# A change to a kernel

A Trainium2 kernel in raw Bass. Each change is traced through the code before it is run; then its result is given, and at the end why.

## The inputs

From the reference program:

~~~python
D_MODEL = 2048
BATCH = 1
SEQ = 256
DEPTH = 1
CTX_LEN = 256
GRID_W = 64
A_HEADS = 8
A_DK = 128
A_DV = 128
A_WIDTH = A_HEADS * A_DK
B_WIDTH = 1024
CONV_W = 3
D_FF = 5632
CHUNK = 64
EPS = 1e-6
REC_COLS = 4 * A_WIDTH
IN_COLS = REC_COLS + A_WIDTH + 3 * B_WIDTH + 2 * D_MODEL
N_META = 16
BLOCK_Q = 128
SB_HEADS = 8
SB_HEAD_DIM = 128
SB_WIDTH = SB_HEADS * SB_HEAD_DIM
DIFF_HEADS = 8
DIFF_QK_DIM = 64
DIFF_V_DIM = 2 * DIFF_QK_DIM
DIFF_QK_WIDTH = DIFF_HEADS * 2 * DIFF_QK_DIM
DIFF_WIDTH = DIFF_HEADS * DIFF_V_DIM
MIX_WIDTH = SB_WIDTH + DIFF_WIDTH
IN_SIZES = (SB_WIDTH, SB_WIDTH, SB_WIDTH, SB_WIDTH,
            DIFF_QK_WIDTH, DIFF_QK_WIDTH, DIFF_WIDTH, DIFF_WIDTH)
IN_WIDTH = 4 * SB_WIDTH + 2 * DIFF_QK_WIDTH + 2 * DIFF_WIDTH
ROPE_THETA = 500000.0
ROT_DIM = DIFF_QK_DIM // 4
RMS_EPS = 1e-6
SUBLN_EPS = 1e-5
_drawn_inputs = setup_inputs
def setup_inputs(seed=0):
    out = dict(first_inputs(seed))
    for name, value in second_inputs(seed + 1).items():
        if name != "x":
            out[name + "_2"] = value
    return out
def setup_inputs(seed=0):
    import zlib
    import numpy as np
    out = dict(_drawn_inputs(seed))
    spreads = {}
    factors = {'ctx': 8.0,
     'c_ctx': 8.0,
     'norm1_g': 6.082,
     'lb_raw': 8.0,
     'a_norm_g': 8.0,
     'norm2_g': 8.0,
     'ffn_db': 8.0,
     'norm_w_2': 3.953,
     'q_norm_w_2': 8.0,
     'k_norm_w_2': 7.693,
     'lambda_q1_2': 4.045,
     'lambda_k1_2': 2.941,
     'subln_w_2': 8.0}
    for name, (base, spread) in spreads.items():
        noise = np.random.default_rng([zlib.crc32(name.encode()), seed]).standard_normal(out[name].shape)
        drawn = base * np.exp(spread * noise) if base else spread * noise
        out[name] = __import__('jax').numpy.asarray(drawn.astype(out[name].dtype))
    for name, factor in factors.items():
        out[name] = (out[name] * factor).astype(out[name].dtype)
    return out
~~~

## The kernel

This version passes the check below. Parts that the changes do not touch are left out, as marked.

~~~python
from contextlib import ExitStack
import numpy as np
import concourse.bass as bass
from concourse import mybir
F32 = mybir.dt.float32
F32R = mybir.dt.float32r
U32 = mybir.dt.uint32
ACT = mybir.ActivationFunctionType
ALU = mybir.AluOpType
AX = mybir.AxisListType
P = 128
D = 2048
KD = D // P
T = 256
HEADS = 8
# ... lines 16 to 21 left out
LAM_INIT = 0.8 - 0.6
LEVELS = 8
NEG = -1e30
DT = 11
# ... lines 26 to 35 stand in the diff
    ("proj", 4, "ssss"),
]
UNIT0, PROD0 = {}, {}
_u = _s = 0
# ... lines 40 to 43 left out
ROWS1 = PROD0["rec"]
# ... lines 45 to 48 left out
for _n, _w in [("norm1", KD), ("norm2", KD), ("final", KD), ("norm_2", KD), ("bmod", 6 * KD), ("lb", 32),
# ... lines 50 to 68 left out
class Chain:
    def __init__(self, eng, sem):
        self.eng, self.sem, self.base, self.n, self.start = eng, sem, 0, 0, 0
# ... lines 72 to 77 left out
    def link(self, ins):
        self.n += 1
        ins.then_inc(self.sem, 1)
        self.eng.wait_ge(self.sem, self.start + self.n)
    def mark(self, ins):
        self.n += 1
        ins.then_inc(self.sem, 1)
    def wait(self):
        self.eng.wait_ge(self.sem, self.start + self.n)
    def wait_but_last(self):
        self.eng.wait_ge(self.sem, self.start + self.n - 1)
# ... lines 89 to 91 left out
def build(nc, xct, metat, crow, vec, con1, con2, wts, wdown, park, outt):
    ctx = ExitStack()
    with ctx:
        base = 16512
        def at(name, kb, shape, dt=F32):
            return nc.alloc_sbuf_tensor_at(name, shape, dt, offset=base + int(kb * 1024))
        def sem(name):
            return ctx.enter_context(nc.semaphore(name))
# ... lines 100 to 102 left out
        HX = at("hx", 64, [P, 4, KD, T], F32R)
# ... lines 104 to 110 left out
        ROW = at("row", 182, [P, 4, P])
        FG = at("fg", 144, [P, 2, HEADS, T])
        VT = at("vt", 160, [P, 2, HEADS * P])
        ST = at("st", 168, [P, 2, HEADS, P])
        QF = at("qf", 176, [P, HEADS, T])
        MRG = at("mrg", 144, [P, 2, KD, T], F32R)
# ... lines 117 to 121 left out
        MIX = at("mix", 130, [P, 2, 2 * HEADS, T], F32R)
# ... lines 123 to 126 left out
        MODV = at("modv", cbase + 2.75, [P, 6 * KD, 2])
# ... lines 128 to 132 left out
        SMALL = at("small", cbase + 4.5, [P, 32])
# ... lines 134 to 136 left out
        KDT = at("kdt", 138, [P, 4, P])
        VS = at("vs", 140, [P, 2, T])
        VCT = at("vct", 142, [P, 2, P])
# ... lines 140 to 145 stand in the diff
        QK = at("qk", 135, [P, 4, T])
        QLA = at("qla", 139, [P, 2, 2, T])
        KS = at("ks", 143, [P, T])
        TT1 = at("tt1", 184, [P, 3, P])
        QLB = at("qlb", 185.5, [P, 1, 2, T])
# ... lines 151 to 156 left out
        UP = at("up", 195.5, [P, T + 8])
        SCB = at("scb", cbase + 4.625, [P, T])
        GA = at("ga", 184, [P, T])
        GB = at("gb", 185, [P, T])
        M1 = at("m1", 186, [P, T])
        M2 = at("m2", 187, [P, T])
# ... lines 163 to 205 left out
        ATS = at("ats", b0 + 18.25, [P, 24])
        OUTS = at("outs", 80, [P, KD, T])
        ACC = ctx.enter_context(nc.psum_tensor("acc", [P, 4, 512], F32))
        AUX = ctx.enter_context(nc.psum_tensor("aux", [P, 4, 512], F32))
        raw_full = [sem(f"raw_full{i}") for i in range(4)]
        hi_half, lo_half = sem("hi_half"), sem("lo_half")
        mm_half = sem("mm_half")
        bank_free = sem("bank_free")
# ... lines 214 to 220 stand in the diff
        n1_ready, h1_aff, hx_ready = sem("n1_ready"), sem("h1_aff"), sem("hx_ready")
        gate_sig = sem("gate_sig")
        kd_ready = sem("kd_ready")
        kd_tr, kdt_ready, v_tr, vt_ready, s_mm, s_ready = (
            sem(n) for n in ("kd_tr", "kdt_ready", "v_tr", "vt_ready", "s_mm", "s_ready"))
        hd_init, hd_ones, ql_ready, ks_ready, qs_ready, tile_mm, tile_read = (
            sem(n) for n in ("hd_init", "hd_ones", "ql_ready", "ks_ready", "qs_ready", "tile_mm", "tile_read"))
        o_mm, o_rstd, on_ready, on_tr, ya_ready = (sem(n) for n in ("o_mm", "o_rstd", "on_ready", "on_tr", "ya_ready"))
        yb_ready, mrg_ready = sem("yb_ready"), sem("mrg_ready")
        in_x1, x1_chunk, sq2_done, ss2_mm, rs2_done, n2_ready, h2_aff, hx2_ready, x1_out, zero_set = (
            sem(n) for n in ("in_x1", "x1_chunk", "sq2_done", "ss2_mm", "rs2_done", "n2_ready", "h2_aff",
                             "hx2_ready", "x1_out", "zero_set"))
        a_copied, cv_ready, cv_sig, s_hidden = sem("a_copied"), sem("cv_ready"), sem("cv_sig"), sem("s_hidden")
        in_x1b, x2_chunk, sq3_done, ss3_mm, rs3_done = (
            sem(n) for n in ("in_x1b", "x2_chunk", "sq3_done", "ss3_mm", "rs3_done"))
        xf_ready, sqm_done, ssm_mm, ms4_done, rs4_done, u2_ready = (
            sem(n) for n in ("xf_ready", "sqm_done", "ssm_mm", "ms4_done", "rs4_done", "u2_ready"))
        at_const, lam_mm, lam_exp, lam_ready, lam_prod = (
            sem(n) for n in ("at_const", "lam_mm", "lam_exp", "lam_ready", "lam_prod"))
        d_sq, d_ms, d_rstd, d_norm, d_rot, d_rope, dv_tr, dvt_ready = (
            sem(n) for n in ("d_sq", "d_ms", "d_rstd", "d_norm", "d_rot", "d_rope", "dv_tr", "dvt_ready"))
        d_sc, d_max, d_exp, d_w, d_wtr, d_wt, d_av, d_osq, d_oms, d_orstd = (
            sem(n) for n in ("d_sc", "d_max", "d_exp", "d_w", "d_wtr", "d_wt", "d_av", "d_osq", "d_oms", "d_orstd"))
        b_v, bv_tr, svt_ready, b_z, b_zs, b_ln, b_sp, b_tail, b_arg, b_a, b_av = (
            sem(n) for n in ("b_v", "bv_tr", "svt_ready", "b_z", "b_zs", "b_ln", "b_sp", "b_tail", "b_arg", "b_a", "b_av"))
        mix_ready = sem("mix_ready")
        out_done = sem("out_done")
        def vc(name, j=0, n=1):
            o = VCOLS[name][0] + j
            return VEC[:, o:o + n]
        def vcd(name, j):
            return VEC[:, bass.ds(VCOLS[name][0] + j, 1)]
# ... lines 253 to 258 left out
        def unit(ph, i, p):
            L = len(KINDS[ph])
            return UNIT0[ph] + i * L + p, UNIT0[ph] // 4 + i * (L // 4) + p // 4
        def prod_index(ph, i, p):
            k = KINDS[ph]
            n = p - k[:p].count("m")
            return PROD0[ph] + i * (len(k) - k.count("m")) + n
        def used(ph, i, p):
            return 2 * (unit(ph, i, p)[0] - UNIT0["rec"])
# ... lines 268 to 271 left out
        def _(sp):
            def load(ph, i, p, first=False):
                u, u4 = unit(ph, i, p)
# ... lines 275 to 277 left out
                else:
                    sp.wait_ge(lo_half, used(ph, i, p) - 6)
                if ph == "down":
                    src = wdown[bass.ds(u - UNIT0[ph], 1)].rearrange("a p t n -> (a p) t n")
                    sp.dma_start(RAW[:, p % 4, 0:DT, :], src).then_inc(raw_full[p % 4], 16)
                else:
                    w = u if UNIT0[ph] < UNIT0["down"] else u - 64
                    src = wts[bass.ds(w, 1)].rearrange("a p t n -> (a p) t n")
                    sp.dma_start(RAW[:, p % 4, :, :], src).then_inc(raw_full[p % 4], 16)
# ... lines 287 to 291 left out
            sp.dma_start(CROW[:], crow.broadcast_to([P, D])).then_inc(in_crow, 16)
# ... lines 293 to 295 left out
            for p in range(len(KINDS["rec"])):
                load("rec", 0, p, p < 4)
            with sp.Fori(1, ITERS["rec"]) as i:
                for p in range(len(KINDS["rec"])):
                    load("rec", i, p)
            for ph, iters, kinds in PHASES[2:4]:
                with sp.Fori(0, iters) as i:
                    for p in range(len(kinds)):
                        load(ph, i, p)
# ... lines 305 to 311 stand in the diff
                    load("up", i, p)
            with sp.Fori(0, ITERS["down"]) as i:
                for p in range(8):
# ... lines 315 to 317 left out
                    load("attn", i, p)
            with sp.Fori(0, ITERS["proj"]) as i:
                for p in range(4):
# ... lines 321 to 332 stand in the diff
            pool.wait_ge(mm_half, 2 * PROD0["down"])
            pool.dma_start(XF[:], park).then_inc(in_x1b, 16)
            pool.dma_start(METT[:], metat.rearrange("(k p) t -> p k t", p=P)).then_inc(in_meta, 16)
            pool.wait_ge(mm_half, 2 * PROD0["attn"])
            pool.dma_start(CON2[:], con2).then_inc(in_con2, 16)
            with pool.Fori(0, ITERS["proj"]) as i:
                for p in range(4):
                    pool.wait_ge(bank_free, prod_index("proj", i, p) + 1)
                    dst = outt[bass.ds(4 * i + p, 1)].rearrange("a p t -> (a p) t")
                    pool.dma_start(dst, OUTS[:, bass.ds(4 * i + p, 1), :].rearrange("p a t -> p (a t)")).then_inc(out_done, 16)
# ... lines 343 to 345 left out
        def _(act):
# ... lines 347 to 350 left out
            def hi(ph, i, p):
                L = len(KINDS[ph])
                if p < L and KINDS[ph][p] == "m":
                    return
                q, slot = prod_index(ph, i, p), prod_index(ph, 0, p) % 2
                act.wait_ge(raw_full[p % 4], 16 * (unit(ph, i, p)[1] + 1))
                for h, (a, b) in enumerate(halves(ph) if p < L else ((0, 8), (8, 16))):
                    need = 2 if ph == "down" and p == L else h + 1
                    act.wait_ge(mm_half, 2 * (q - 2) + need)
                    A.activation(HI[:, slot, a:b, :], RAW[:, p % 4, a:b, :], ACT.Copy).then_inc(hi_half, 1)
            def done(ph, i, p):
                act.wait_ge(mm_half, 2 * prod_index(ph, i, p) + 2)
            act.wait_ge(in_vec, 16)
            A.activation(CS[:], VEC[:, VCOLS["c"][0]:VCOLS["c"][0] + 2 * KD].rearrange("p (k s) -> p k s", s=2),
                         ACT.Sigmoid).then_inc(c_sig, 1)
# ... lines 366 to 375 left out
            act.wait_ge(in_crow, 16)
            A.activation(CGATE[:], CROW[:], ACT.Sigmoid).then_inc(crow_sig, 1)
# ... lines 378 to 382 left out
            with act.Fori(0, ITERS["mod1"]) as i:
                for p in (0, 1):
                    j = 2 * i + p
                    act.wait_ge(n1_ready, j + 1)
                    for s in range(2):
                        ins = A.activation(HN1[:, s, :], N1[:, s, :], ACT.Identity,
                                           bias=MODV[:, bass.ds(j, 1), s:s + 1].rearrange("p a b -> p (a b)"),
                                           scale=AM1[:, bass.ds(j, 1), s:s + 1].rearrange("p a b -> p (a b)"))
                    ins.then_inc(h1_aff, 1)
# ... lines 392 to 406 stand in the diff
                A.activation(ST[:, :, bass.ds(i, 1), :].rearrange("p s a d -> p s (a d)"),
                             AUX[:, 2, 0:2 * P].rearrange("p (s d) -> p s d", s=2), ACT.Copy).then_inc(s_ready, 1)
            GSIG = 3 * HEADS
            def mix_norm(i):
                act.wait_ge(o_mm, 1 + i + 1)
                for t in range(2):
                    ins = A.activation(ON[:, t, :], AUX[:, 3, t * P:(t + 1) * P], ACT.Square,
                                       accum_out=SMALL[:, 4 + t:5 + t])
# ... lines 415 to 418 left out
            def mix_head(i, peeled):
                f = FG[:, :, bass.ds(i, 1), :].rearrange("p d a t -> p d (a t)")
                qf = QF[:, bass.ds(i, 1), :].rearrange("p a t -> p (a t)")
# ... lines 422 to 430 left out
                hi("mix", i, 1)
                hi("mix", i, 2)
                if not peeled:
                    mix_norm(i - 1)
                done("mix", i, 0)
                act.wait_ge(bank_free, prod_index("mix", i, 0))
                A.activation(SGG[:], ACC[:, 0, 0:T], ACT.Sigmoid).then_inc(gate_sig, 1)
                hi("mix", i, 3)
                hi("mix", i, 4)
# ... lines 440 to 444 left out
            mix_norm(HEADS - 1)
            ch.straight()
            act.wait_ge(ya_ready, 1 + HEADS)
# ... lines 448 to 466 stand in the diff
            act.wait_ge(ss2_mm, 1 + KD + 1)
            ch.link(A.activation(RS2[:], AUX[:, 0, 0:T], ACT.Ln, bias=SMALL[:, 0:1]))
            A.activation(RS2[:], RS2[:], ACT.Exp, scale=-0.5).then_inc(rs2_done, 1)
            ch.straight()
            for g in range(4):
                act.wait_ge(n2_ready, g + 1)
                for k in range(4):
                    j = 4 * g + k
                    ins = A.activation(N2[:, 4 * (g % 2) + k, :], N2[:, 4 * (g % 2) + k, :], ACT.Identity, bias=MODV[:, 48 + j, 0:1],
                                       scale=AM2[:, j:j + 1])
                ins.then_inc(h2_aff, 1)
            with act.Fori(0, ITERS["up"]) as i:
                for jj in range(2):
                    hi("up", i, 2 * jj + 1)
                    done("up", i, 2 * jj)
# ... lines 482 to 484 left out
                    A.activation(AT[:, 1:5, 1:GRID + 1], ACC[:, 2 * jj, 0:T].rearrange("p (r c) -> p r c", c=GRID), ACT.Copy)
                    A.activation(CV[:], ACC[:, 2 * jj, 0:T], ACT.Identity, scale=vcd("dw", 4 * FF + j),
                                 bias=vcd("db", j)).then_inc(a_copied, 1)
                    hi("up", i, 2 * jj + 2)
# ... lines 489 to 491 left out
            with act.Fori(0, ITERS["down"]) as i:
                for jj in range(2):
                    for q in range(4):
                        hi("down", i, 4 * jj + q + 1)
                    act.wait_ge(bank_free, prod_index("down", i, 4 * jj + 3) + 1)
                    act.wait_ge(ss3_mm, 1 + 2 * i + jj)
                    x = XF[:, bass.ds(2 * i + jj, 1), :].rearrange("p a t -> p (a t)")
# ... lines 499 to 514 left out
            with act.Fori(0, ITERS["attn"]) as i:
# ... lines 516 to 528 left out
                for c in range(2):
                    for t, (a, b) in enumerate(((0, P + NMETA), (P + NMETA, P + NMETA + TA))):
                        ins = A.activation(SS[:, c, a:b], SS[:, c, a:b], ACT.Exp,
                                           bias=ATS[:, 2 * t + c:2 * t + c + 1],
                                           accum_out=ATS[:, 4 + 2 * t + c:5 + 2 * t + c])
# ... lines 534 to 552 left out
                for g, p in ((0, 6), (1, 7)):
                    done("attn", i, p)
                    A.activation((GSB, GDF)[g][:], ACC[:, p % 4, 0:T], ACT.Sigmoid).then_inc(gate_sig, 1)
# ... lines 556 to 562 left out
        def _(pe):
# ... lines 564 to 567 left out
            def prod(ph, i, p, xh, xl, out, groups=None, bank_wait=None, between=None,
                     inputs=None):
                q, slot = prod_index(ph, i, p), prod_index(ph, 0, p) % 2
                if bank_wait is None:
                    pe.wait_ge(bank_free, q - 3)
                elif bank_wait is not False:
                    pe.wait_ge(bank_free, bank_wait)
                n = halves(ph)[1][1]
                for h, (a, b) in enumerate(halves(ph)):
                    if h and between:
                        between()
                    pe.wait_ge(lo_half, used(ph, i, p) + h + 1)
                    for k in range(a, b):
                        if inputs and k % 4 == 0:
                            pe.wait_ge(inputs, k // 4 + 1)
                        first, last = groups(k) if groups else (k == 0, k == n - 1)
                        o = out(k)
                        mm(o, HI[:, slot, k, :], xh(k), start=first, stop=False)
                        mm(o, HI[:, slot, k, :], xl(k), start=False, stop=False)
                        ins = mm(o, LO[:, slot, k, :], xh(k), start=False, stop=last)
                    ins.then_inc(mm_half, 1)
            def turn(i, p):
                pe.wait_ge(bank_free, unit("mod1", i, p)[0] + 1)
                mm(AUX[:, (p + 1) % 4, 0:2], ROW[0:2, p, :], c1("ident")[0:2, 0:2], start=True, stop=True).then_inc(col_mm, 1)
            def rows(i, p, first=False):
                u, u4 = unit("mod1", i, p)
                pe.wait_ge(raw_full[p], 16 * (u4 + 1))
                if not first:
                    pe.wait_ge(bank_free, u - 3)
                for k in range(KD):
                    ins = mm(ACC[0:2, p, 0:P], CS[:, k, :], RAW[:, p, k, :], start=k == 0, stop=k == KD - 1)
# ... lines 599 to 621 left out
                        turn(i, p - 1)
                turn(i, 3)
            pe.wait_ge(hx_ready, KD)
# ... lines 625 to 631 stand in the diff
                    for d in range(2):
# ... lines 633 to 645 stand in the diff
                pe.wait_ge(s_ready, 1 + i)
                for d in range(2):
                    for t in range(2):
                        ins = mm(AUX[:, 2, d * P:(d + 1) * P], KDT[:, 2 * d + t, :], VCT[:, t, :], start=t == 0, stop=t == 1)
                ins.then_inc(s_mm, 1)
            pe.wait_ge(s_ready, 1 + HEADS)
# ... lines 652 to 662 left out
            def mix_same(i):
                pe.wait_ge(ks_ready, i + 1)
                pe.wait_ge(ya_ready, i)
# ... lines 666 to 668 left out
            def mix_outputs(i):
# ... lines 670 to 672 left out
                for t in range(2):
                    o = AUX[:, 3, t * P:(t + 1) * P]
                    for s in range(2):
                        mm(o, SC[:, s, t * P:(t + 1) * P], VT[:, s, bass.ds(i * P, P)], start=s == 0, stop=False)
# ... lines 677 to 687 left out
            def mix_head(i, peeled):
                xh, xl = (lambda k: HX[:, 0, k, :]), (lambda k: HX[:, 1, k, :])
                prod("mix", i, 0, xh, xl, lambda k: ACC[:, 0, 0:T], between=None if peeled else lambda: mix_level(i - 1, 7))
# ... lines 691 to 694 left out
                prod("mix", i, 1, xh, xl, lambda k: ACC[:, 1, 0:T], between=lambda: mix_level(i, 1))
# ... lines 696 to 698 left out
                prod("mix", i, 2, xh, xl, lambda k: ACC[:, 2, 0:T], between=lambda: mix_level(i, 3))
                mix_level(i, 4)
                prod("mix", i, 3, xh, xl, lambda k: ACC[:, 3, 0:T], between=lambda: mix_level(i, 5))
# ... lines 702 to 705 left out
            mix_level(HEADS - 1, 7)
            mix_outputs(HEADS - 1)
            mix_turn(HEADS - 1, True)
            pe.wait_ge(ya_ready, 1 + HEADS)
            pe.wait_ge(yb_ready, HEADS)
# ... lines 711 to 721 stand in the diff
            with pe.Fori(0, ITERS["out"]) as i:
                def squares(n):
# ... lines 724 to 730 stand in the diff
            with pe.Fori(0, ITERS["up"]) as i:
                for p in range(4):
                    prod("up", i, p, lambda k: HX[:, 0, k, :], lambda k: HX[:, 1, k, :], lambda k: ACC[:, p, 0:T],
# ... lines 734 to 737 left out
            with pe.Fori(0, ITERS["down"]) as i:
# ... lines 739 to 744 left out
                for jj in range(2):
                    for q in range(4):
                        p = 4 * jj + q
                        u = prod_index("down", i, p)
                        if jj == 0:
                            pe.wait_ge(s_hidden, 1 + DT * (q + 1))
                        prod("down", i, p, lambda k: SH[:, DT * q + k, :], lambda k: SL[:, DT * q + k, :],
                             lambda k: ACC[:, jj, 0:T], lambda k: (q == 0 and k == 0, q == 3 and k == DT - 1),
# ... lines 753 to 768 left out
            with pe.Fori(0, ITERS["attn"]) as i:
# ... lines 770 to 785 left out
                pe.wait_ge(bank_free, prod_index("attn", i, 2) + 1)
# ... lines 787 to 816 left out
                pe.wait_ge(bank_free, prod_index("attn", i, 5) + 1)
# ... lines 818 to 834 left out
            pe.wait_ge(mix_ready, 1 + 2 * HEADS)
            with pe.Fori(0, ITERS["proj"]) as i:
                for p in range(4):
                    prod("proj", i, p, lambda k: MIX[:, 0, k, :], lambda k: MIX[:, 1, k, :], lambda k: ACC[:, p, 0:T])
        @block.vector
        def _(dve):
            V = nc.vector
            for one in (vt_ready, ya_ready, s_hidden, mix_ready):
# ... lines 843 to 845 left out
            def lo(ph, i, p, only=(0, 1)):
                L = len(KINDS[ph])
                if p < L and KINDS[ph][p] == "m":
                    return
                s, slot = prod_index(ph, i, p) - ROWS1, prod_index(ph, 0, p) % 2
                for h in only:
                    a, b = (halves(ph) if p < L else ((0, 8), (8, 16)))[h]
                    dve.wait_ge(hi_half, 2 * s + h + 1)
                    V.tensor_tensor(LO[:, slot, a:b, :], RAW[:, p % 4, a:b, :], HI[:, slot, a:b, :].bitcast(F32),
# ... lines 855 to 865 stand in the diff
                ins = V.tensor_tensor(dst_lo, src, dst_hi.bitcast(F32), ALU.subtract)
                return ins
            V.memset(SMALL[:], 0.0)
            V.memset(ONESR[:], 1.0 / D)
# ... lines 870 to 875 left out
            r0, r1 = vc("lb", 0, 16), vc("lb", 16, 16)
# ... lines 877 to 880 left out
            V.tensor_tensor(CS[:], CS[:], vc("c", 0, 2 * KD).rearrange("p (k s) -> p k s", s=2), ALU.mult).then_inc(c_silu, 1)
            dve.wait_ge(lb_exp, 1)
            link(V.tensor_tensor(LBV[:, 2, :], LBV[:, 0, :], LBV[:, 1, :], ALU.add))
            link(V.reciprocal(LBV[:, 2, :], LBV[:, 2, :]))
            link(V.tensor_tensor(LBV[:, 0, :], LBV[:, 0, :], LBV[:, 2, :], ALU.mult))
            link(V.tensor_scalar(LBV[:, 1, :], LBV[:, 0, :], -1.0, 1.0, ALU.mult, ALU.add))
            def rows(i, p):
                done("mod1", i, p)
                V.tensor_copy(ROW[0:2, p, :], ACC[0:2, p, 0:P]).then_inc(bank_free, 1)
            def mod1(i, peeled):
                for b in range(2):
# ... lines 892 to 895 left out
                    V.tensor_scalar(MODV[:, bass.ds(j, 1), :].rearrange("p a b -> p (a b)"), AUX[:, 2 * b + 1, 0:2],
                                    vcd("bmod", j), None, ALU.add)
                    dve.wait_ge(col_mm, 4 * i + 2 * b + 2)
                    link(V.tensor_scalar(SMALL[:, 12:14], AUX[:, (2 * b + 2) % 4, 0:2], vcd("bmod", KD + j), 1.0,
                                         ALU.add, ALU.add))
                    am = AM1[:, bass.ds(j, 1), :].rearrange("p a s -> p (a s)")
# ... lines 902 to 904 left out
                    V.tensor_tensor(N1[:], XC[:, :, bass.ds(j, 1), :].rearrange("p s a t -> p s (a t)"), RS1[:],
                                    ALU.mult).then_inc(n1_ready, 1)
                    dve.wait_ge(h1_aff, 1 + j + 1)
                    hh = HX[:, 0:3:2, bass.ds(j, 1), :].rearrange("p s a t -> p s (a t)")
                    hl = HX[:, 1:4:2, bass.ds(j, 1), :].rearrange("p s a t -> p s (a t)")
# ... lines 910 to 913 left out
            for g in range(4):
                dve.wait_ge(sq1_done, g + 1)
                q = SQ1[:, g % 2]
                link(V.tensor_tensor(q[:, 0:2], q[:, 0:2], q[:, 2:4], ALU.add))
                ins = V.tensor_tensor(SS1[:] if g == 0 else q[:, 0], q[:, 0], q[:, 1], ALU.add)
                if g > 0:
                    link(ins)
                    ins = V.tensor_tensor(SS1[:], SS1[:], q[:, 0], ALU.add)
# ... lines 922 to 928 stand in the diff
                ch.enter(i - 1, CHAIN["v_mod1"])
                mod1(i, False)
            ch.leave(ITERS["mod1"] - 1, "v_mod1")
            lo("rec", 0, 0)
            with dve.Fori(0, ITERS["rec"]) as i:
                ch.enter(i, CHAIN["v_rec"])
                def head(t, d):
                    return t[:, d, bass.ds(i, 1), :].rearrange("p a t -> p (a t)")
                def gate(d):
                    dve.wait_ge(gate_sig, 3 * i + d + 1)
                    l0 = LBV[:, 0, bass.ds(HEADS * d + i, 1)]
# ... lines 940 to 955 stand in the diff
                mark(V.tensor_tensor_scan(EXC[:, 0, 0:T - 1][:, ::-1], FC[:, 0, 1:T][:, ::-1], ONE[:, 0:T - 1], 1.0,
                                          ALU.mult, ALU.mult))
# ... lines 958 to 976 stand in the diff
            ch.leave(ITERS["rec"], "v_rec")
            GSIG = 3 * HEADS
            link(V.memset(UP[:], 0.0))
            ch.straight()
            dve.wait_ge(vt_ready, 1 + HEADS)
# ... lines 982 to 988 stand in the diff
                mark(V.tensor_scalar(ON[:, 0, :], AUX[:, 3, 0:P], SMALL[:, 10:11], None, ALU.mult))
                V.tensor_scalar(ON[:, 1, :], AUX[:, 3, P:T], SMALL[:, 11:12], None, ALU.mult).then_inc(on_ready, 1)
            def mix_ya(i):
                x = lambda d: YAB[:, d, bass.ds(i, 1), :].rearrange("p a t -> p (a t)")
                dve.wait_ge(on_tr, i + 1)
                link(V.scalar_tensor_tensor(YT[:], AUX[:, 2, T:2 * T], vc("anorm"), GS[:], ALU.mult, ALU.mult))
                split_small(x(0), x(1), YT[:]).then_inc(ya_ready, 1)
# ... lines 996 to 1011 left out
            def mix_head(i, peeled):
                def level(l):
# ... lines 1014 to 1017 left out
                    q, row = (QLB, 2 * T) if l % 3 == 2 else (QLA, 4 * T)
                    q = bass.AP(q[:].tensor, l % 3 % 2 * 2 * T, [[row, P], [2 * h, blocks], [h, 2], [1, h]])
# ... lines 1020 to 1030 left out
                    row = 3 * (T, P)[l % 2]
# ... lines 1032 to 1041 left out
                V.tensor_tensor(KS[:], QK[:, 1, :], QK[:, 3, :], ALU.add).then_inc(ks_ready, 1)
# ... lines 1043 to 1054 left out
                if not peeled:
                    mix_ya(i - 1)
                    dve.wait_ge(ya_ready, 1 + i)
                dve.wait_ge(gate_sig, GSIG + i + 1)
                V.tensor_tensor(GS[:], ACC[:, 0, 0:T], SGG[:], ALU.mult).then_inc(bank_free, 1)
                done("mix", i, 1)
                V.tensor_copy(SCB[:], ACC[:, 1, 0:T]).then_inc(bank_free, 1)
# ... lines 1062 to 1065 left out
                lo("mix", i, 4)
                done("mix", i, 2)
                V.tensor_tensor(UP[:, 1:T + 1], ACC[:, 2, 0:T], SCB[:], ALU.mult).then_inc(bank_free, 1)
                dve.wait_ge(bank_free, prod_index("mix", i, 2) + 1)
                link(V.tensor_scalar(SGG[:], UP[:, 1:T + 1], w(1), None, ALU.mult))
                link(V.scalar_tensor_tensor(SGG[:], UP[:, 0:T], w(0), SGG[:], ALU.mult, ALU.add))
                link(V.scalar_tensor_tensor(SGG[:], UP[:, 2:T + 2], w(2), SGG[:], ALU.mult, ALU.add))
# ... lines 1073 to 1079 left out
                done("mix", i, 3)
                V.tensor_tensor(SCB[:], ACC[:, 3, 0:T], SGG[:], ALU.mult).then_inc(bank_free, 1)
                dve.wait_ge(bank_free, prod_index("mix", i, 3) + 1)
# ... lines 1083 to 1089 left out
            ch.leave(ITERS["mix"] - 1, "v_mix")
            tile_copy(HEADS - 1, 8)
            mix_on(HEADS - 1)
            mix_ya(HEADS - 1)
# ... lines 1094 to 1110 stand in the diff
                    o = lambda s: MRG[:, s, bass.ds(j, 1), :].rearrange("p a t -> p (a t)")
                    link(V.tensor_copy(o(0), M1[:]))
                    V.tensor_tensor(o(1), M1[:], o(0).bitcast(F32), ALU.subtract).then_inc(mrg_ready, 1)
            ch.leave(ITERS["merge"], "v_merge")
            GSIG += 2 * KD
            dve.wait_ge(mrg_ready, KD)
            V.memset(SQ2[:, 1, :], 0.0)
            V.memset(ZERO[:], 0.0).then_inc(zero_set, 1)
            dve.wait_ge(in_x1, 16)
# ... lines 1120 to 1131 stand in the diff
                if g < 4:
                    V.tensor_tensor(N2[:, 4 * (g % 2):4 * (g % 2) + 4, :], X1[:, 4 * g:4 * g + 4, :],
                                    RS2[:].unsqueeze(1).broadcast_to([P, 4, T]), ALU.mult).then_inc(n2_ready, 1)
                if g > 0:
                    n = N2[:, 4 * ((g - 1) % 2):4 * ((g - 1) % 2) + 4, :]
                    dve.wait_ge(h2_aff, g)
                    split_small(HX[:, 0, 4 * g - 4:4 * g, :], HX[:, 1, 4 * g - 4:4 * g, :], n).then_inc(hx2_ready, 1)
# ... lines 1139 to 1142 left out
            with dve.Fori(0, ITERS["up"]) as i:
                ch.enter(i, CHAIN["v_up"])
                for jj in range(2):
# ... lines 1146 to 1148 left out
                    lo("up", i, 2 * jj + 1)
# ... lines 1150 to 1155 left out
                    for n, rc in enumerate(taps[1:], 1):
                        a, w = tap(*rc)
                        if n == 4:
                            lo("up", i, 2 * jj + 2, (0,))
                        if n == 2:
                            dve.wait_ge(bank_free, prod_index("up", i, 2 * jj) + 1)
# ... lines 1162 to 1165 left out
                    V.tensor_tensor(CV[:], CV[:], CV2[:], ALU.add).then_inc(cv_ready, 1)
# ... lines 1167 to 1169 left out
                    V.tensor_tensor(CV2[:], ACC[:, 2 * jj + 1, 0:T], S1[:], ALU.mult).then_inc(bank_free, 1)
                    dve.wait_ge(bank_free, prod_index("up", i, 2 * jj + 1) + 1)
# ... lines 1172 to 1178 left out
            with dve.Fori(0, ITERS["down"]) as i:
                for jj in range(2):
# ... lines 1181 to 1186 left out
                    V.scalar_tensor_tensor(xf, ACC[:, jj, 0:T], g2, xf, ALU.mult, ALU.add).then_inc(bank_free, 4)
# ... lines 1188 to 1196 left out
            for k in range(KD):
                V.scalar_tensor_tensor(XF[:, k, :], XF[:, k, :], vc("final", k), RSF[:], ALU.mult, ALU.mult).then_inc(xf_ready, 1)
# ... lines 1199 to 1217 left out
            with dve.Fori(0, ITERS["attn"]) as i:
                ch.enter(i, CHAIN["v_attn"])
                def take(p, dst, n):
                    done("attn", i, p)
                    V.tensor_copy(dst, ACC[:, p % 4, 0:n]).then_inc(bank_free, 1)
# ... lines 1223 to 1230 left out
                dve.wait_ge(bank_free, prod_index("attn", i, 1) + 1)
# ... lines 1232 to 1238 left out
                V.scalar_tensor_tensor(DN[:, 1, :], DQK[:, 1, :], vc("kn"), DR[:, 1, :], ALU.mult, ALU.mult).then_inc(d_norm, 1)
# ... lines 1240 to 1253 left out
                V.tensor_tensor(DQK[:, 1, :], DQK[:, 1, :], DR[:, 1, :], ALU.add).then_inc(d_rope, 1)
# ... lines 1255 to 1290 left out
                V.scalar_tensor_tensor(LM[0:NMETA, :], ZM[0:NMETA, :], 0.0, LM[0:NMETA, :], ALU.max, ALU.add).then_inc(b_sp, 1)
# ... lines 1292 to 1301 left out
                dve.wait_ge(gate_sig, GSIG + 2 * i + 2)
                V.tensor_tensor(GSB[:], ACC[:, 2, 0:T], GSB[:], ALU.mult).then_inc(bank_free, 1)
                V.tensor_tensor(GDF[:], ACC[:, 3, 0:T], GDF[:], ALU.mult).then_inc(bank_free, 1)
                dve.wait_ge(bank_free, prod_index("attn", i, 8))
# ... lines 1306 to 1312 left out
            def put(i, p):
                done("proj", i, p)
                V.tensor_tensor(OUTS[:, bass.ds(4 * i + p, 1), :].rearrange("p a t -> p (a t)"), ACC[:, p, 0:T], XF[:, bass.ds(4 * i + p, 1), :].rearrange("p a t -> p (a t)"),
                                ALU.add).then_inc(bank_free, 1)
            dve.wait_ge(mix_ready, 1 + 2 * HEADS)
# ... lines 1318 to 1350 left out
def kernel(**inputs):
# ... lines 1352 to 1360 left out
    wm, wi = units(g["w_mod"][0]), units(g["w_in"][0])
    pab = np.concatenate([units(g["w_pa"][0]), units(g["w_pb"][0])], axis=2)
    wo, wu = units(g["w_o"][0]), units(g["w_up"][0])
    w2, wo2 = units(g["w_in_2"][0]), units(g["w_out_2"][0])
    wmt = g["w_mod"][0].T.reshape(6 * KD, P, KD, P)
    order = []
    for j in range(KD):
# ... lines 1368 to 1379 stand in the diff
        order += [w2[b + h] for b in (32, 40, 48, 0, 8, 16, 24, 56)]
    order += [wo2[j] for j in range(KD)]
    wts = np.stack(order)
# ... lines 1383 to 1393 left out
    arrays = {
        "xct": np.stack([g["x"][0].T, g["ctx"][0].T]), "metat": np.ascontiguousarray(g["meta_2"].T),
        "crow": g["c"].reshape(1, D), "vec": vec,
# ... lines 1397 to 1400 left out
    args.append(nc.dram_tensor("park", (P, KD, T), F32, kind="Internal").ap())
# ... lines 1402 to 1404 left out
    return np.ascontiguousarray(r.results[0]["outt"].reshape(D, T).T)[None]
~~~

## The check

Each version is built for the chip and then run in the instruction-level simulator with its race detector on. The run must end, and the outputs must be finite and agree with the reference within bounds. A version can fail by a data race, a semaphore race, a deadlock, NaN or inf, wrong values, a read of memory that it has not written, or a refusal by the build. The simulator fills memory that was never written with NaN and refuses most reads of bytes that still belong to an earlier tile.

## Change 1, to the kernel above

~~~diff
--- before.py
+++ after.py
@@ -26,10 +26,10 @@
 DH = 6
 PHASES = [
     ("mod1", 8, "rrrr"),
-    ("rec", 8, "smmsmmsmmsmm"),
+    ("rec", 8, "smsmsmsm"),
     ("mix", 8, "ssss"),
-    ("merge", 4, "ssssssssssss"),
-    ("out", 4, "ssss"),
+    ("merge", 4, "sssmsssmsssmsssm"),
+    ("out", 4, "smsmsmsm"),
     ("up", 22, "ssss"),
     ("down", 8, "ssssssss"),
     ("attn", 8, "ssssssss"),
@@ -140,6 +140,7 @@
         SGQ = at("sgq", 143, [P, T])
         ONE = at("one", 184, [P, T])
         CROW = at("crow_all", 185, [P, D])
+        CROWB = at("crow_b", 176, [P, D])
         CGATE = at("cgate", 160, [P, D])
         AR = at("ar", 128, [P, 4, T])
         TT0 = at("tt0", 132, [P, 3, T])
@@ -214,7 +215,8 @@
         v_chain, a_chain = sem("v_chain"), sem("a_chain")
         in_vec, in_con, in_x, in_con2, in_meta = (sem(n) for n in ("in_vec", "in_con", "in_x", "in_con2", "in_meta"))
         c_sig, c_silu, ones_set = sem("c_sig"), sem("c_silu"), sem("ones_set")
-        in_crow, crow_sig = sem("in_crow"), sem("crow_sig")
+        in_crow, crow_sig, crow_set, crow_out, in_crowb = (
+            sem(n) for n in ("in_crow", "crow_sig", "crow_set", "crow_out", "in_crowb"))
         col_mm = sem("col_mm")
         lb_exp, lb_max = sem("lb_exp"), sem("lb_max")
         sq1_done, sq1_read, ss1_mm, rs1_done = sem("sq1_done"), sem("sq1_read"), sem("ss1_mm"), sem("rs1_done")
@@ -305,7 +307,7 @@
             sp.wait_ge(ya_ready, 1 + HEADS)
             sp.dma_start(X1[:], xct[0].rearrange("(k p) t -> p k t", p=P)).then_inc(in_x1, 16)
             with sp.Fori(0, ITERS["out"]) as i:
-                for p in range(4):
+                for p in range(8):
                     load("out", i, p)
             with sp.Fori(0, ITERS["up"]) as i:
                 for p in range(4):
@@ -321,12 +323,18 @@
                     load("proj", i, p)
         @block.gpsimd
         def _(pool):
+            pool.wait_ge(crow_set, 1)
+            pool.dma_start(park[:, 0:KD // 2, :].rearrange("p k t -> p (k t)"), CROW[:]).then_inc(crow_out, 16)
             pool.wait_ge(bank_free, PROD0["mix"])
             nc.gpsimd.memset(AR[:, 1:4:2, :], 1.0).then_inc(hd_ones, 1)
             with pool.Fori(1, ITERS["mix"]) as i:
                 pool.wait_ge(bank_free, PROD0["mix"])
                 pool.wait_ge(qs_ready, i)
                 nc.gpsimd.memset(AR[:, 1:4:2, :], 1.0).then_inc(hd_ones, 1)
+            pool.wait_ge(crow_out, 16)
+            pool.wait_ge(ya_ready, 1 + HEADS)
+            pool.dma_start(CROWB[:], park[:, 0:KD // 2, :].rearrange("p k t -> p (k t)")).then_inc(in_crowb, 16)
+            pool.wait_ge(in_crowb, 16)
             pool.wait_ge(bank_free, PROD0["up"])
             pool.dma_start(park, X1[:]).then_inc(x1_out, 16)
             pool.wait_ge(x1_out, 16)
@@ -392,15 +400,15 @@
             hi("rec", 0, 0)
             with act.Fori(0, ITERS["rec"]) as i:
                 for d in (0, 1):
-                    hi("rec", i, 3 * d + 3)
-                    done("rec", i, 3 * d)
-                    act.wait_ge(bank_free, prod_index("rec", i, 3 * d) - 3)
+                    hi("rec", i, 2 * d + 2)
+                    done("rec", i, 2 * d)
+                    act.wait_ge(bank_free, prod_index("rec", i, 2 * d) - 3)
                     A.activation(SG[:, d].rearrange("p s t -> p (s t)"), ACC[:, d, :], ACT.Sigmoid).then_inc(gate_sig, 1)
-                hi("rec", i, 9)
+                hi("rec", i, 6)
                 act.wait_ge(kd_tr, 1 + i + 1)
                 A.activation(KDT[:].rearrange("p a b -> p (a b)"), AUX[:, 0, :], ACT.Copy).then_inc(kdt_ready, 1)
-                hi("rec", i, 12)
-                done("rec", i, 9)
+                hi("rec", i, 8)
+                done("rec", i, 6)
                 act.wait_ge(bank_free, prod_index("rec", i, 0))
                 A.activation(SGQ[:], ACC[:, 3, 0:T], ACT.Sigmoid).then_inc(gate_sig, 1)
                 act.wait_ge(s_mm, 1 + i + 1)
@@ -448,19 +456,19 @@
             act.wait_ge(yb_ready, HEADS)
             with act.Fori(0, ITERS["merge"]) as i:
                 for jj in range(4):
-                    p = 3 * jj
+                    p, b = 4 * jj, 3 * jj
                     hi("merge", i, p + 1)
                     done("merge", i, p)
                     act.wait_ge(bank_free, prod_index("merge", i, p))
-                    A.activation(GA[:], ACC[:, p % 4, 0:T], ACT.Sigmoid).then_inc(gate_sig, 1)
+                    A.activation(GA[:], ACC[:, b % 4, 0:T], ACT.Sigmoid).then_inc(gate_sig, 1)
                     hi("merge", i, p + 2)
                     done("merge", i, p + 1)
-                    A.activation(GB[:], ACC[:, (p + 1) % 4, 0:T], ACT.Sigmoid).then_inc(gate_sig, 1)
-                    hi("merge", i, p + 3)
+                    A.activation(GB[:], ACC[:, (b + 1) % 4, 0:T], ACT.Sigmoid).then_inc(gate_sig, 1)
+                    hi("merge", i, p + 4)
             with act.Fori(0, ITERS["out"]) as i:
                 for jj in range(4):
-                    hi("out", i, jj + 1)
-                    act.wait_ge(bank_free, prod_index("out", i, jj) + 1)
+                    hi("out", i, 2 * jj + 2)
+                    act.wait_ge(bank_free, prod_index("out", i, 2 * jj) + 1)
                     act.wait_ge(ss2_mm, 1 + 4 * i + jj)
                     A.activation(SQ2[:, jj % 2, :], X1[:, bass.ds(4 * i + jj, 1), :].rearrange("p a t -> p (a t)"),
                                  ACT.Square).then_inc(sq2_done, 1)
@@ -625,7 +633,7 @@
             with pe.Fori(0, ITERS["rec"]) as i:
                 xch, xcl = (lambda k: HX[:, 0:3:2, k, :]), (lambda k: HX[:, 1:4:2, k, :])
                 for p in range(3):
-                    prod("rec", i, 3 * p, xch, xcl, lambda k: ACC[:, p, :].rearrange("p (s t) -> p s t", s=2))
+                    prod("rec", i, 2 * p, xch, xcl, lambda k: ACC[:, p, :].rearrange("p (s t) -> p s t", s=2))
                 def turns():
                     pe.wait_ge(kd_ready, i + 1)
                     pe.wait_ge(kdt_ready, 1 + i)
@@ -633,13 +641,13 @@
                         for t in range(2):
                             ins = pe.transpose(AUX[:, 0, (2 * d + t) * P:(2 * d + t + 1) * P], EXC[:, d, t * P:(t + 1) * P], c1("ident"))
                     ins.then_inc(kd_tr, 1)
-                    pe.wait_ge(bank_free, prod_index("rec", i, 6) + 1)
+                    pe.wait_ge(bank_free, prod_index("rec", i, 4) + 1)
                     pe.wait_ge(vt_ready, 1 + i)
                     for s in range(2):
                         for t in range(2):
                             ins = pe.transpose(AUX[:, 1, (2 * s + t) * P:(2 * s + t + 1) * P], VS[:, s, t * P:(t + 1) * P], c1("ident"))
                     ins.then_inc(v_tr, 1)
-                prod("rec", i, 9, lambda k: HX[:, 0, k, :], lambda k: HX[:, 1, k, :], lambda k: ACC[:, 3, 0:T],
+                prod("rec", i, 6, lambda k: HX[:, 0, k, :], lambda k: HX[:, 1, k, :], lambda k: ACC[:, 3, 0:T],
                      between=turns)
                 pe.wait_ge(kdt_ready, 1 + i + 1)
                 pe.wait_ge(vt_ready, 1 + i + 1)
@@ -711,11 +719,11 @@
             with pe.Fori(0, ITERS["merge"]) as i:
                 xh, xl = (lambda k: HX[:, 0, k, :]), (lambda k: HX[:, 1, k, :])
                 for jj in range(4):
-                    p = 3 * jj
-                    prod("merge", i, p, xh, xl, lambda k: ACC[:, p % 4, 0:T])
-                    prod("merge", i, p + 1, xh, xl, lambda k: ACC[:, (p + 1) % 4, 0:T])
+                    p, b = 4 * jj, 3 * jj
+                    prod("merge", i, p, xh, xl, lambda k: ACC[:, b % 4, 0:T])
+                    prod("merge", i, p + 1, xh, xl, lambda k: ACC[:, (b + 1) % 4, 0:T])
                     prod("merge", i, p + 2, lambda k: YAB[:, 2 * (k // 8), k % 8, :], lambda k: YAB[:, 2 * (k // 8) + 1, k % 8, :],
-                         lambda k: ACC[:, (p + 2) % 4, (k // 8) * T:(k // 8 + 1) * T], lambda k: (k % 8 == 0, k % 8 == 7))
+                         lambda k: ACC[:, (b + 2) % 4, (k // 8) * T:(k // 8 + 1) * T], lambda k: (k % 8 == 0, k % 8 == 7))
             pe.wait_ge(mrg_ready, KD)
             pe.wait_ge(zero_set, 1)
             mm(AUX[:, 0, 0:T], ONESR[:], ZERO[:], start=True, stop=False)
@@ -724,7 +732,7 @@
                     pe.wait_ge(sq2_done, 1 + 4 * i + n + 1)
                     mm(AUX[:, 0, 0:T], ONESR[:], SQ2[:, n % 2, :], start=False, stop=False).then_inc(ss2_mm, 1)
                 for jj in range(4):
-                    prod("out", i, jj, lambda k: MRG[:, 0, k, :], lambda k: MRG[:, 1, k, :], lambda k: ACC[:, jj, 0:T],
+                    prod("out", i, 2 * jj, lambda k: MRG[:, 0, k, :], lambda k: MRG[:, 1, k, :], lambda k: ACC[:, jj, 0:T],
                          between=lambda: squares(jj - 1))
             pe.wait_ge(sq2_done, 1 + KD)
             mm(AUX[:, 0, 0:T], ONESR[:], SQ2[:, 1, :], start=False, stop=True).then_inc(ss2_mm, 1)
@@ -855,11 +863,11 @@
                                     ALU.subtract).then_inc(lo_half, 1)
             def done(ph, i, p):
                 dve.wait_ge(mm_half, 2 * prod_index(ph, i, p) + 2)
-            def mod_unit(i, p, n):
-                dve.wait_ge(raw_full[p % 4], 16 * (unit("rec", i, p)[1] + 1))
+            def mod_unit(ph, i, p, col, row):
+                dve.wait_ge(raw_full[p % 4], 16 * (unit(ph, i, p)[1] + 1))
                 w = RAW[:, p % 4].rearrange("p k n -> p (k n)")
-                V.scalar_tensor_tensor(w, w, 1.0, CROW[:], ALU.mult, ALU.mult,
-                                       accum_out=MODV[:, bass.ds(2 * KD + 8 * i + n, 1), 0:1].rearrange("p a b -> p (a b)")
+                V.scalar_tensor_tensor(w, w, 1.0, row[:], ALU.mult, ALU.mult,
+                                       accum_out=MODV[:, bass.ds(col, 1), 0:1].rearrange("p a b -> p (a b)")
                                        ).then_inc(lo_half, 2)
             def split_small(dst_hi, dst_lo, src, ready=None):
                 link(V.tensor_copy(dst_hi, src))
@@ -922,7 +930,8 @@
                 ins.then_inc(sq1_read, 1)
                 dve.wait_ge(sq1_read, g + 1)
             dve.wait_ge(crow_sig, 1)
-            link(V.tensor_tensor(CROW[:], CROW[:], CGATE[:], ALU.mult))
+            V.tensor_tensor(CROW[:], CROW[:], CGATE[:], ALU.mult).then_inc(crow_set, 1)
+            dve.wait_ge(crow_set, 1)
             mod1(0, True)
             ch.straight()
             with dve.Fori(1, ITERS["mod1"]) as i:
@@ -940,16 +949,15 @@
                     l1 = LBV[:, 1, bass.ds(HEADS * d + i, 1)]
                     mark(V.tensor_scalar(head(FG, d), SG[:, d, 0, :], l1, l0, ALU.mult, ALU.add))
                     V.tensor_scalar(FC[:, d, :], SG[:, d, 1, :], l1, l0, ALU.mult, ALU.add).then_inc(bank_free, 1)
-                mod_unit(i, 1, 0)
-                mod_unit(i, 2, 1)
-                lo("rec", i, 3)
+                m = lambda n: mod_unit("rec", i, 2 * n + 1, 2 * KD + 4 * i + n, CROW)
+                m(0)
+                lo("rec", i, 2)
                 gate(0)
-                mod_unit(i, 4, 2)
-                mod_unit(i, 5, 3)
-                lo("rec", i, 6)
+                m(1)
+                lo("rec", i, 4)
                 gate(1)
                 ch.wait()
-                dve.wait_ge(bank_free, prod_index("rec", i, 3) + 1)
+                dve.wait_ge(bank_free, prod_index("rec", i, 2) + 1)
                 dve.wait_ge(kd_tr, 1 + i)
                 V.memset(EXC[:, 0, T - 1:T], 1.0)
                 mark(V.memset(EXC[:, 1, 0:1], 1.0))
@@ -958,19 +966,17 @@
                 link(V.tensor_tensor_scan(EXC[:, 1, 1:T], FC[:, 1, 0:T - 1], ONE[:, 0:T - 1], 1.0, ALU.mult, ALU.mult))
                 link(V.tensor_scalar(FC[:], FC[:], -1.0, 1.0, ALU.mult, ALU.add))
                 V.tensor_tensor(EXC[:], EXC[:], FC[:], ALU.mult).then_inc(kd_ready, 1)
-                mod_unit(i, 7, 4)
-                mod_unit(i, 8, 5)
-                lo("rec", i, 9)
-                done("rec", i, 6)
+                m(2)
+                lo("rec", i, 6)
+                done("rec", i, 4)
                 dve.wait_ge(v_tr, 1 + i)
                 V.tensor_copy(VS[:].rearrange("p s t -> p (s t)"), ACC[:, 2, :]).then_inc(bank_free, 1)
+                m(3)
+                lo("rec", i, 8)
                 dve.wait_ge(v_tr, 1 + i + 1)
                 dve.wait_ge(s_mm, 1 + i)
                 mark(V.tensor_copy(VCT[:].rearrange("p t d -> p (t d)"), AUX[:, 1, T:2 * T]))
                 V.tensor_copy(VT[:, :, bass.ds(i * P, P)], AUX[:, 1, 0:T].rearrange("p (t d) -> p t d", t=2)).then_inc(vt_ready, 1)
-                mod_unit(i, 10, 6)
-                mod_unit(i, 11, 7)
-                lo("rec", i, 12)
                 dve.wait_ge(gate_sig, 3 * i + 3)
                 V.tensor_tensor(QF[:, bass.ds(i, 1), :].rearrange("p a t -> p (a t)"), ACC[:, 3, 0:T], SGQ[:],
                                 ALU.mult).then_inc(bank_free, 1)
@@ -982,7 +988,8 @@
             dve.wait_ge(s_mm, 1 + HEADS)
             dve.wait_ge(bank_free, PROD0["mix"])
             dve.wait_ge(lo_half, used("mix", 0, 0))
-            link(V.tensor_tensor(MODV[:, 2 * KD:6 * KD, 0], MODV[:, 2 * KD:6 * KD, 0], vc("bmod", 2 * KD, 4 * KD), ALU.add))
+            dve.wait_ge(crow_out, 16)
+            link(V.tensor_tensor(MODV[:, 2 * KD:4 * KD, 0], MODV[:, 2 * KD:4 * KD, 0], vc("bmod", 2 * KD, 2 * KD), ALU.add))
             ch.straight()
             def mix_on(i):
                 dve.wait_ge(o_rstd, i + 1)
@@ -1094,17 +1101,19 @@
             ch.straight()
             GSIG += HEADS
             dve.wait_ge(ya_ready, 1 + HEADS)
+            dve.wait_ge(in_crowb, 16)
             with dve.Fori(0, ITERS["merge"]) as i:
                 ch.enter(i, CHAIN["v_merge"])
                 for jj in range(4):
-                    p, j = 3 * jj, 4 * i + jj
+                    p, b, j = 4 * jj, 3 * jj, 4 * i + jj
                     lo("merge", i, p + 1)
                     lo("merge", i, p + 2)
-                    lo("merge", i, p + 3)
+                    mod_unit("merge", i, p + 3, 4 * KD + j, CROWB)
+                    lo("merge", i, p + 4)
                     done("merge", i, p + 2)
                     dve.wait_ge(gate_sig, GSIG + 2 * j + 2)
-                    V.tensor_tensor(M1[:], ACC[:, (p + 2) % 4, 0:T], GA[:], ALU.mult).then_inc(bank_free, 1)
-                    V.tensor_tensor(M2[:], ACC[:, (p + 2) % 4, T:2 * T], GB[:], ALU.mult).then_inc(bank_free, 1)
+                    V.tensor_tensor(M1[:], ACC[:, (b + 2) % 4, 0:T], GA[:], ALU.mult).then_inc(bank_free, 1)
+                    V.tensor_tensor(M2[:], ACC[:, (b + 2) % 4, T:2 * T], GB[:], ALU.mult).then_inc(bank_free, 1)
                     dve.wait_ge(bank_free, prod_index("merge", i, p + 2))
                     V.tensor_tensor(M1[:], M1[:], M2[:], ALU.add).then_inc(bank_free, 1)
                     dve.wait_ge(bank_free, prod_index("merge", i, p + 2) + 1)
@@ -1120,12 +1129,15 @@
             with dve.Fori(0, ITERS["out"]) as i:
                 for jj in range(4):
                     j = 4 * i + jj
-                    lo("out", i, jj + 1)
-                    done("out", i, jj)
+                    mod_unit("out", i, 2 * jj + 1, 5 * KD + j, CROWB)
+                    lo("out", i, 2 * jj + 2)
+                    done("out", i, 2 * jj)
                     x1 = X1[:, bass.ds(j, 1), :].rearrange("p a t -> p (a t)")
                     g1 = MODV[:, bass.ds(32 + j, 1), 0:1].rearrange("p a b -> p (a b)")
                     V.scalar_tensor_tensor(x1, ACC[:, jj, 0:T], g1, x1, ALU.mult, ALU.add).then_inc(bank_free, 1)
             dve.wait_ge(bank_free, PROD0["up"])
+            dve.wait_ge(lo_half, used("up", 0, 0))
+            link(V.tensor_tensor(MODV[:, 4 * KD:6 * KD, 0], MODV[:, 4 * KD:6 * KD, 0], vc("bmod", 4 * KD, 2 * KD), ALU.add))
             link(V.scalar_tensor_tensor(AM2[:], MODV[:, 64:80, 0], 1.0, vc("norm2", 0, KD), ALU.add, ALU.mult))
             dve.wait_ge(rs2_done, 1)
             for g in range(5):
@@ -1368,12 +1380,13 @@
         order += [wm[j], wm[KD + j]]
     for h in range(HEADS):
         for n, b in enumerate((8, 16, 24, 0)):
-            order += [wi[b + h], wmt[2 * KD + 8 * h + 2 * n], wmt[2 * KD + 8 * h + 2 * n + 1]]
+            order += [wi[b + h], wmt[2 * KD + 4 * h + n]]
     for h in range(HEADS):
         order += [wi[b + h] for b in (32, 48, 56, 40)]
     for j in range(KD):
-        order += [wi[64 + j], wi[80 + j], pab[j]]
-    order += [wo[j] for j in range(KD)]
+        order += [wi[64 + j], wi[80 + j], pab[j], wmt[4 * KD + j]]
+    for j in range(KD):
+        order += [wo[j], wmt[5 * KD + j]]
     for j in range(FF):
         order += [wu[j], wu[FF + j]]
     for h in range(HEADS):
~~~

### Trace

**Step 1. Inventory, in diff order.**
- `PHASES`: rec goes to "smsmsmsm", merge to four "sssm", out to "smsmsmsm".
- `CROWB`: new [P, 2048] F32 at KB 176.
- Semaphores `crow_set`, `crow_out`, `in_crowb`.
- SP: out loads 8 units per trip.
- Pool: saves `CROW` to `park`, later loads `CROWB` from it.
- ACT, PE: unit numbers in rec, merge, out; bank index `b` in merge.
- DVE: `mod_unit` takes phase, column and row; `CROW` product signals `crow_set`; rec, merge and out consume the "m" units; the bias add on `MODV` splits in two.
- Host: `order` rearranged.

**Step 2. Unit totals.** Before: 32+96+32+48+16 = 224. After: 32+64+32+64+32 = 224. So up still starts at unit 224, and `u - 64` after down stays valid. All starts and lengths are multiples of 4, so `p // 4` and `p % 4` agree with the four `raw_full` counters.

**Step 3. Product indices.** rec p = 0,2,4,6,8 gives n = 0,1,2,3,4. merge p = 0,1,2,4 gives 0,1,2,3, and p = 16 gives 12. out p = 8 gives 4. Every trip has an even count, so the slot parity from `prod_index(ph, 0, p) % 2` holds. In merge `b = 3*jj` gives banks 0,1,2 / 3,0,1 / 2,3,0 / 1,2,3, twelve products per trip, matching the product index mod 4. ACT, PE and DVE all use `b`.

**Step 4. Is `lo_half` raised in unit order?** A load waits `used(...) - 6`, which is unit u-4 finished. DVE in rec runs m 1, lo 2, m 3, lo 4, m 5, lo 6, m 7, lo 8, after lo 0 before the loop. merge runs p+1, p+2, p+3 (m), p+4. out runs 2jj+1 (m), 2jj+2. Each gives 2, in order, at first, middle and last trips. At the end of rec the m unit 63 brings 128 and `used("mix",0,0)` = 2*64 = 128. At the end of out `used("up",0,0)` = 2*192 = 384, met when the last m unit completes.

**Step 5. Does the earlier `lo("rec", i, 8)` hang?** DVE now does lo 8 before `dve.wait_ge(v_tr, 1 + i + 1)`. It needs `hi("rec", i, 8)`. ACT reaches that after `act.wait_ge(kd_tr, 1 + i + 1)`. PE raises `kd_tr` in `turns()`, after the first half of product 6, which needs lo 6 and `kd_ready`; DVE issued both already. hi 8 also waits the matmuls of product 4, which `done("rec", i, 4)` already passed on DVE, and a load that needs only unit 4. PE's `bank_free` wait for product 4 is met by the `VS` copy, issued before lo 8. No cycle.

**Step 6. merge and out for a cycle.** `hi("merge", i, p + 4)` needs unit p consumed and product p+1 done; ACT has done both by then. DVE's lo p+4 needs that hi, and nothing on ACT before it waits for the M1/M2 work of the same jj; `bank_free >= prod_index(p)` concerns the preceding one. In out, m then lo 2jj+2 needs hi 2jj+2, which ACT issues before its own `bank_free` wait. SP issues 8 out loads to match. The Pool wait on `ya_ready` is met by the last `mix_ya`, which stands before DVE's `in_crowb` wait. No hang.

**Step 7. Columns and weights.** rec: column 32+4i+n with `wmt[2*KD + 4*h + n]`, covering 32..63. merge: 64+j with `wmt[4*KD + j]`. out: 80+j with `wmt[5*KD + j]`. Unit order in `order` matches each pattern: block, m in rec and out; two `wi`, `pab`, m in merge. The bias add covers 32..63 before mix and 64..95 after out. Printed readers: `g1` at 32+j in out, ACT's 48+j after `n2_ready`, AM2's 64:80 after the linked second add. All come after their bias. The `g2` expression is left out.

**Step 8. Chain counts.** The removed `link` on `CROW` and the added one on `MODV` stand outside loops. rec and merge bodies keep their printed links and marks. `crow_set` with its wait orders the later reads of `CROW`, as needed: the Trainium skill's VectorE page says the DRAIN does not make a same-engine read after write safe.

**Step 9. `park`.** Written by the `CROW` DMA, read after `crow_out` 16, then overwritten by X1 only after `in_crowb` 16. The DMA page states that the full 16 means the data landed, so both hazards close. Shapes: 8*256 = 2048 per partition on both sides.

**Step 10. `CROWB` bytes.** KB 176 to 184. `QF` fills 176..184 exactly, `ROW` 182..184. `MRG` ends at 144+32 = 176; `GA` starts at 184. The load waits `ya_ready` 9, raised by the last `mix_ya`, whose PE inputs depend on the last head's q tiles, so `QF` is finished on the printed path. The `ROW` use ended in mod1. DVE reads `CROWB` only after `in_crowb`. The places of `X1`, `SQ2` and `ZERO` are left out; whether one of them lies there during merge or out cannot be formed.

**Step 11. Overwriting `CROW` at 185..193.** `TT1` reaches 185.5 and `QLB` 187.5, both mix tiles. DVE waits `crow_out` 16 before its mix writes, which closes those of DVE. Could ACT write there earlier? `A.activation(SGG[:], ...)` is gated by `done("mix", i, 0)` and `bank_free`, neither of which follows DVE's `crow_out` wait on the printed lines. The place of `SGG` and ACT's lines 422 to 430 are left out. A collision would be a race with the Pool DMA's read; it stays open, without a printed address behind it.

**Step 12. New operands.** `mod_unit` has two SBUF inputs starting at partition 0 and an SBUF accumulator column; `CROWB` has the shape and dtype of `CROW`. The in-place RAW write is followed by `lo_half` 2 before the slot reloads.

**Step 13. Weighing.** Indices, banks, order of `lo_half`, columns and the `park` round trip agree. The riskiest new access is the late `CROWB` load over `QF`, closed by `pool.wait_ge(ya_ready, 1 + HEADS)` and DVE's `in_crowb` wait. The remaining danger is a race of the `CROW` save with an ACT tile of mix at an unseen address. The forecast is a pass, with a data race as the second possibility.

Verdict before the run: it passes the check (chance of passing: 66 in 100).

### Result

The version passed the check. It also gave the right result on a Trainium2 chip.

## Why change 1 passed

A near version failed with a data race:

~~~text
RaceCondition: Single-core race (core 0)
WRITE(tt1_98) without proper synchronization with prior op READ(crow_all_90) that updates crow_out to 16, but this WRITE only waited on crow_out >= 0. The prior op is SDMA packets on SWDGE queue 0 (qPoolDynamic) engines 0,1,2,3,4,5,6,7,8,9,10,11,12,13,14,15 (#0 on engine 0).
Prior Instruction I-1092 :  PL DMACopy wait:S[crow_set]>=1 out=[dt.float32@park_set:[[4096, 128], [1, 2048]]] in=[dt.float32@crow_all_90_set:[[2048, 128], [1, 2048]]] queue=qPoolDynamic mode=Copy oob_is_err=True cce_op=AluOpType.bypass single_packet=False ant_dge_precooked=False  update:S[crow_out]+=16
[cut]
~~~

From that version to this one:

~~~diff
--- before.py
+++ after.py
@@ -308,5 +308,5 @@
             sp.dma_start(X1[:], xct[0].rearrange("(k p) t -> p k t", p=P)).then_inc(in_x1, 16)
             with sp.Fori(0, ITERS["out"]) as i:
-                for p in range(4):
+                for p in range(8):
                     load("out", i, p)
             with sp.Fori(0, ITERS["up"]) as i:
@@ -989,4 +989,5 @@
             dve.wait_ge(bank_free, PROD0["mix"])
             dve.wait_ge(lo_half, used("mix", 0, 0))
+            dve.wait_ge(crow_out, 16)
             link(V.tensor_tensor(MODV[:, 2 * KD:4 * KD, 0], MODV[:, 2 * KD:4 * KD, 0], vc("bmod", 2 * KD, 2 * KD), ALU.add))
             ch.straight()
~~~

The delicate place is the lifetime of `CROW`. `at("crow_all", 185, [P, D])` covers KB 185 to 193, and Pool's DMA reads it into `park` with `.then_inc(crow_out, 16)`. The mix tiles reuse those bytes: `at("tt1", 184, [P, 3, P])` ends at 185.5, and `QLB` then runs to 187.5.

Once `mod_unit` has finished with `CROW` in rec, nothing else on DVE tells it that the DMA has also finished reading. The line `dve.wait_ge(crow_out, 16)`, ahead of the mix code, says so.

The near version lacks that line. It also keeps SP's `range(4)` for the out loads where "smsmsmsm" has eight units a trip; that is a separate fault, which this race message does not concern. Its message names the pair: `WRITE(tt1_98)` against `READ(crow_all_90)`, where the write "only waited on crow_out >= 0". The writer's instruction is cut; likely it is DVE's first mix work on `TT1`. The overlap is 0.5 KiB per partition.

The rule comes from the message and from the Trainium skill's DMA page: the full 16 on the semaphore means all data has landed, and the mere issue of Pool's DMA does not order DVE's write after it. Pool's own `pool.wait_ge(crow_out, 16)` protects only its reload of `park`, not DVE's overwrite. A lost race could put mix data into the saved row and so into `CROWB`; that damage was not run.

The trace in hindsight. The forecast was right. Step 11 decided it: it formed the overlap of `CROW` with `TT1` and `QLB` and closed it with DVE's `crow_out` wait, the line the near version lacks. Step 13 ranked the `CROWB` load as riskier, but the near run speaks for the `CROW` save.

Steps 10 and 11 left open the places of `X1`, `SQ2`, `ZERO` and `SGG`, and ACT's unprinted mix lines; the pass shows no race there in the simulator run, and the chip gave the right result, though that does not prove the ordering on the chip.

To carry over. When a change makes a DMA read an SBUF buffer whose bytes later tiles reuse and, as here, nothing else orders their writes after that read, check that each engine writing those tiles waits for that DMA's full completion count, or for a signal that follows another engine's wait for it; a wait on the issuing queue does not by itself hold back another engine.
